# A change to a kernel

A Trainium2 kernel in Tile for eight cores. Each change is traced through the code before it is run; then its result is given, and at the end why.

## The inputs

From the reference program:

~~~python
D_MODEL = 1024
BATCH = 1
SEQ = 512
DEPTH = 1
DEC_BATCH = 1
DEC_SEQ = 1024
PAST_LEN = 128
GRID_W = 64
HEAD_DIM = 64
RMS_EPS = 1e-6
NEG_INF = -1e30
NA_HEADS = 8
NA_WIN_ROWS = 8
NA_WIN_COLS = 16
NA_COL_BLOCK = 16
NA_KEY_COLS = NA_COL_BLOCK + NA_WIN_COLS
DIFF_HEADS = 4
DIFF_Q_BLOCK = 128
DIL_PAIRS = ((128, 1), (512, 4), (2048, 16))
DIL_GROUPS = 3
DIL_HEADS = 4
DIL_Q_BLOCK = 64
A_W = NA_HEADS * HEAD_DIM
B_QK = DIFF_HEADS * 2 * HEAD_DIM
B_W = DIFF_HEADS * 2 * HEAD_DIM
C_QKV = DIL_GROUPS * DIL_HEADS * HEAD_DIM
C_W = DIL_HEADS * HEAD_DIM
N_BRANCH = 3
IN_SPLITS = (A_W, A_W, A_W, A_W, B_QK, B_QK, B_W, B_W, C_QKV, C_QKV, C_QKV, C_W, N_BRANCH * D_MODEL)
IN_WIDTH = 4 * A_W + 2 * B_QK + 2 * B_W + 3 * C_QKV + C_W + N_BRANCH * D_MODEL
kernel_name = 'hybrid_natten_diff_dilated_encoder'
_drawn_inputs = setup_float32
def setup_float32(seed: int = 0) -> dict:
    key = jax.random.key(0)
    ks = jax.random.split(key, 13)
    f32 = jnp.float32
    nrm = lambda k_, shape: jax.random.normal(k_, shape, dtype=f32)
    return {
        'x_prompt': nrm(ks[0], (BATCH, SEQ, D_MODEL)),
        'x_sample': nrm(ks[1], (DEC_BATCH, DEC_SEQ, D_MODEL)),
        'g_norm': 1.0 + 0.05 * nrm(ks[2], (DEPTH, D_MODEL)),
        'w_in': nrm(ks[3], (DEPTH, D_MODEL, IN_WIDTH)) * D_MODEL ** -0.5,
        'b_gate': 0.1 * nrm(ks[4], (DEPTH, N_BRANCH, D_MODEL)),
        'rpb': 0.1 * nrm(ks[5], (DEPTH, NA_HEADS, 2 * NA_WIN_ROWS - 1, 2 * NA_WIN_COLS - 1)),
        'lam_qk': 0.1 * nrm(ks[6], (DEPTH, 4, HEAD_DIM)),
        'g_diff': 1.0 + 0.05 * nrm(ks[7], (DEPTH, 2 * HEAD_DIM)),
        'w_br_a': nrm(ks[8], (DEPTH, A_W, D_MODEL)) * A_W ** -0.5,
        'w_br_b': nrm(ks[9], (DEPTH, B_W, D_MODEL)) * B_W ** -0.5,
        'w_br_c': nrm(ks[10], (DEPTH, C_W, D_MODEL)) * C_W ** -0.5,
        'w_out': nrm(ks[11], (DEPTH, D_MODEL, D_MODEL)) * D_MODEL ** -0.5,
        'g_final': 1.0 + 0.05 * nrm(ks[12], (D_MODEL,)),
    }
def setup_float32(seed=0):
    import zlib
    import numpy as np
    out = dict(_drawn_inputs(seed))
    spreads = {}
    factors = {'b_gate': 5.637, 'rpb': 8.0, 'g_diff': 4.317}
    for name, (base, spread) in spreads.items():
        noise = np.random.default_rng([zlib.crc32(name.encode()), seed]).standard_normal(out[name].shape)
        drawn = base * np.exp(spread * noise) if base else spread * noise
        out[name] = __import__('jax').numpy.asarray(drawn.astype(out[name].dtype))
    for name, factor in factors.items():
        out[name] = (out[name] * factor).astype(out[name].dtype)
    return out
def setup_inputs():
    return {k: jnp.asarray(v).astype(jnp.bfloat16) for k, v in setup_float32(0).items()}
~~~

## The kernel

This version passes the check below. Parts that the changes do not touch are left out, as marked.

~~~python
import numpy as np
import ml_dtypes
import concourse.bass as bass
from concourse import mybir
from concourse.libnrt import PhysicalAddress
from concourse.replica_groups import get_dma_mask_from_physical, logical_to_physical_core_id
BF = mybir.dt.bfloat16
F32 = mybir.dt.float32
F16 = mybir.dt.float16
AF = mybir.ActivationFunctionType
ALU = mybir.AluOpType
AX = mybir.AxisListType
GROUP = [list(range(8))]
NEG = -1e30
LAM_INIT = 0.2
EPS = 1e-6
def input_shard_spec():
    ax = ("core_a", "core_b", "hbm")
    return {"x_prompt": (None, ax, None), "x_sample": (None, ax, None)}
def _slopes(n):
    return 2.0 ** (-8.0 * np.arange(1, n + 1) / n)
def _table_b():
    out = np.zeros((8, 128, 1792), np.float16)
    a = np.arange(128)[:, None]
    f = np.arange(1792)[None, :]
    for c in range(8):
        out[c] = -_slopes(4)[c // 2] * np.abs(2 * a + (c % 2) - (f - 768))
    return out
# ... lines 29 to 43 left out
A_KINDS = ((0, 0, 8, 16), (0, 12, 0, 16), (8, 12, 4, 16))
A_NK = (256, 384, 384)
A_OFF = (0, 256, 640)
# ... lines 47 to 51 left out
        k0 = 4 if kind == 2 else 0
        nr = A_NK[kind] // 32
        for ci, (cb, ks) in enumerate(((0, 0), (1, 8), (3, 32))):
# ... lines 55 to 65 left out
def _sel_a():
    out = np.zeros((128, 8, 128), np.float32)
    for cb, ks in enumerate((0, 8, 24, 32)):
        for b2 in range(2):
            for rr in range(2):
                for j in range(32):
                    out[64 * rr + ks + j, cb * 2 + b2, 32 * (2 * b2 + rr) + j] = 1.0
    return out.astype(ml_dtypes.bfloat16)
C_QA, C_K0, C_KA, C_ZA, C_KB, C_QB, C_Q1, C_Q0, C_K1, C_K2, C_ZC, C_Q2, C_ZB, C_VB, C_V0, C_VA, C_V1, C_V2 = (
    0, 64, 128, 192, 256, 384, 512, 576, 640, 704, 768, 832, 896, 1024, 1152, 1216, 1280, 1344)
NW = 1408
def kernel(tc, ins, outs):
    nc = tc.nc
    spool = tc.sbuf_pool(name="const", bufs=1)
    wpool = tc.sbuf_pool(name="work", bufs=2)
    ppool = tc.psum_pool(name="ps", bufs=1)
    dpool = tc.tile_pool(name="dr", bufs=1, space=bass.MemoryType.DRAM)
    with spool as sp, wpool as wp, ppool as pp, dpool as dp:
        _body(tc, nc, ins, outs, sp, wp, pp, dp)
def _body(tc, nc, ins, outs, sp, wp, pp, dp):
    V, S, G, T, Y = nc.vector, nc.scalar, nc.gpsimd, nc.tensor, nc.sync
    load = {"v": 0.0, "s": 0.0}
    def evac(out, in_, n, scale=None, fast=False):
        cv = n * (0.6 if fast else 1.1) + 80
        cs = n * 0.87 + 110
        if load["v"] + cv <= load["s"] + cs:
            load["v"] += cv
            if scale is None:
                return V.tensor_copy(out, in_)
            return V.tensor_scalar_mul(out, in_, scale)
        load["s"] += cs
        if scale is None:
            return S.copy(out, in_)
        return S.activation(out, in_, AF.Copy, scale=scale)
    def mm_ps(shape, name, dt=F32):
        return pp.tile(shape, dt, name=name, tag="mm", bufs=2)
    with tc.block(schedule_with_timeline_sim=True):
        eps = sp.tile([128, 1], F32, name="eps")
        V.memset(eps[:], EPS)
        S.activation(eps[:], eps[:], AF.Square)
        xs = sp.tile([128, 1024], BF, name="xs", tag="xs")
        xp = sp.tile([64, 1024], BF, name="xp", tag="xp")
        Y.dma_start(out=xs[:], in_=ins["x_sample"][0])
        Y.dma_start(out=xp[:], in_=ins["x_prompt"][0])
        gn = sp.tile([128, 8], BF, name="gn")
        S.dma_start(out=gn[:], in_=ins["g_norm"][0].rearrange("(k p) -> p k", p=128))
        ident = sp.tile([128, 128], BF, name="ident")
        idt = nc.inline_tensor(np.eye(128, dtype=ml_dtypes.bfloat16), "idt")
        S.dma_start(out=ident[:], in_=idt[:, :])
        lq = sp.tile([128, 4, 64], BF, name="lq")
        S.dma_start(out=lq[:], in_=ins["lam_qk"][0:1].rearrange("o a b -> o (a b)").to_broadcast([128, 256]).rearrange("p (a b) -> p a b", a=4))
        gd = sp.tile([128, 1], BF, name="gd")
        S.dma_start(out=gd[:], in_=ins["g_diff"][0].rearrange("(p o) -> p o", o=1))
        bg = sp.tile([24, 128], BF, name="bg")
        S.dma_start(out=bg[:], in_=ins["b_gate"][0].rearrange("b (k p) -> (b k) p", p=128))
# ... lines 121 to 125 left out
        w1 = sp.tile([128, 8, 1024], BF, name="w1", tag="big3")
        w2 = sp.tile([128, 8, NW - 1024], BF, name="w2", tag="w2")
        def wc(k, col, n):
            return w1[:, k, col:col + n] if col < 1024 else w2[:, k, col - 1024:col - 1024 + n]
        def ldw(col, off, n, reg, mul):
            Y.dma_start(out=wc(slice(None), col, n), in_=win[:, :, bass.ds(reg * mul + off, n)])
        oc = lambda base, g: base + g * 256
        tabB = sp.tile([128, 1792], F16, name="tabB")
# ... lines 134 to 136 left out
        tabC = sp.tile([128, 1152], F32, name="tabC")
        tcc_ = nc.inline_tensor(_table_c(), "tabC_c")
        bias = sp.tile([128, 3, 1024], BF, name="biasA")
        selA = sp.tile([128, 8, 128], BF, name="selA", tag="selA")
        gfb = sp.tile([128, 1024], BF, name="gfb")
        mhalf = sp.tile([128, 1], F32, name="mhalf")
        V.memset(mhalf[:], -0.5)
        giS = sp.tile([128, 8, 128], BF, name="giS", tag="mTs")
        giP = sp.tile([128, 8, 64], BF, name="giP", tag="mTp")
        hS = sp.tile([128, 8, 1024], BF, name="hS", tag="big1")
        hP = sp.tile([128, 8, 512], BF, name="hP", tag="big2")
        id2 = sp.tile([128, 128], BF, name="id2")
        V.tensor_scalar_mul(id2[:], ident[:], 2.0)
        gnf = sp.tile([128, 8], F32, name="gnf")
        V.tensor_copy(gnf[:], gn[:])
        for (xt, n, gi) in ((xs, 128, giS), (xp, 64, giP)):
            ss = wp.tile([128, 1], F32, name="ss0")
            jk = wp.tile([128, 1024], BF, name="jk")
            if n == 64:
                S.activation(jk[0:n, :], xt[:], AF.Square, scale=1.0 / 32, accum_out=ss[0:n, :])
                V.tensor_scalar_add(ss[0:n, :], ss[0:n, :], EPS)
            else:
                V.tensor_tensor_reduce(out=jk[0:n, :], in0=xt[:], in1=xt[:], op0=ALU.mult, op1=ALU.add, scale=1.0 / 1024, scalar=EPS, accum_out=ss[0:n, :])
            rs = wp.tile([128, 1], F32, name="rs0")
            G.tensor_tensor(rs[0:n, :], ss[0:n, :], mhalf[0:n, :], op=ALU.pow)
            dg = wp.tile([128, 128], BF, name="dg")
            V.tensor_scalar_mul(dg[0:n, 0:n], ident[0:n, 0:n], rs[0:n, :])
            for kh in range(2):
                pt = pp.tile([128, 4, n], F32, name="pt0", tag="T", bufs=2)
                for k in range(4):
                    T.matmul(pt[:, k, :], xt[:, (4 * kh + k) * 128:(4 * kh + k + 1) * 128], dg[0:n, 0:n], start=True, stop=True)
                if kh == 0 or n == 64:
                    V.tensor_tensor(gi[:, 4 * kh:4 * kh + 4, :], pt[:], gnf[:, 4 * kh:4 * kh + 4].unsqueeze(2).to_broadcast([128, 4, n]), op=ALU.mult)
                else:
                    for k in range(4):
                        S.activation(gi[:, 4 + k, :], pt[:, k, :], AF.Copy, scale=gnf[:, 4 + k:5 + k])
        with tc.collective(replica_groups=GROUP, shared_outs=[hS[:], hP[:]], sems=3) as cc:
            for sem, ht, gi, ks in ((cc.sems[0], hS, giS, slice(0, 4)), (cc.sems[1], hS, giS, slice(4, 8)), (cc.sems[2], hP, giP, slice(0, 8))):
                inc = cc.remote_dma_broadcast_einops(ht[:, ks, :], gi[:, ks, :], remote_sem=sem, repeat="R p k t -> S p k (R t)")
                cc.wait_inc(sem, inc, acquire=[ht[:, ks, :]])
        warm = pp.tile([128, 512], F32, name="warm", tag="O", bufs=1)
        for _ in range(8):
            T.matmul(warm[:], giS[:, 0, :], giS[:, 0:4, :], start=True, stop=True)
        xrs = sp.tile([128, 1024], BF, name="xrs", tag="xs")
        xrp = sp.tile([128, 512], BF, name="xrp", tag="xp")
        for t in (selA[0:1, 0, 0:1], bias[0:1, 0, 0:1], gfb[0:1, 0:1], xrs[0:1, 0:1], xrs[64:65, 0:1], xrp[0:1, 0:1], xrp[32:33, 0:1], xrp[64:65, 0:1], xrp[96:97, 0:1]):
            G.tensor_copy(t, hS[0:1, 7, 0:1])
        V.tensor_copy(tabC[0:1, 0:1], hS[0:1, 0, 0:1])
        V.tensor_copy(tabB[0:1, 0:1], hS[0:1, 0, 0:1])
# ... lines 186 to 207 left out
        def tables_c():
            Y.dma_start(out=selA[:], in_=sA[:, :, :])
            Y.dma_start(out=bias[:], in_=mk[:, :, :])
        def tables():
            for r in range(8):
                G.dma_start(out=ub[r * 16:(r + 1) * 16, :, :], in_=band[:, :, 7 - r:23 - r, :].rearrange("p c a b -> p c (a b)"))
            for kind in range(3):
                n = A_NK[kind]
                o = 0 if kind == 2 else 128
                bv = bias[:, :, A_OFF[kind]:A_OFF[kind] + n]
                G.tensor_tensor(bv, bv, ub[:, :, o:o + n], op=ALU.add)
        ub = sp.tile([128, 3, 512], BF, name="ub", tag="recvs")
        sA = nc.inline_tensor(_sel_a(), "selA_c")
        band = sp.tile([16, 3, 23, 32], BF, name="band", tag="tg")
        def band_build():
            z = wp.tile([1, 640], BF, name="z640", bufs=1)
            V.memset(z[:], 0.0)
            rpd = dp.tile([1, 640], BF, name="rpd")
            S.dma_start(out=rpd[:], in_=z[:])
            flip = wp.tile([16, 16], BF, name="flip", bufs=1)
# ... lines 228 to 231 left out
            br = wp.tile([16, 15, 48], BF, name="br", bufs=1)
            S.dma_start(out=br[:], in_=bass.AP(tensor=rpd[:].tensor, offset=rpd[:].offset + 64 - 16, ap=[[1, 16], [31, 15], [1, 48]]))
            V.memset(band[:], 0.0)
            for lo, hi in ((0, 10), (10, 15)):
                pf = mm_ps([128, 480], "pfl")
                n = (hi - lo) * 48
                T.matmul(pf[0:16, 0:n], flip[:], br[:, lo:hi, :].rearrange("p a b -> p (a b)"), start=True, stop=True)
                pv = pf[0:16, 0:n].rearrange("p (a b) -> p a b", b=48)
                for ci in range(3):
                    V.tensor_copy(band[:, ci, 4 + lo:4 + hi, :], pv[:, :, 16 - 8 * ci:48 - 8 * ci])
        lprod = sp.tile([128, 2, 64], F32, name="lprod")
        lsum = sp.tile([128, 2], F32, name="lsum")
        V.tensor_tensor(lprod[:], lq[:, 0:4:2, :], lq[:, 1:4:2, :], op=ALU.mult)
        V.tensor_reduce(lsum[:], lprod[:], axis=AX.X, op=ALU.add)
        lexp = sp.tile([128, 2], F32, name="lexp")
        S.activation(lexp[:], lsum[:], AF.Exp)
        nlam = sp.tile([128, 1], F32, name="nlam")
        V.tensor_tensor(nlam[:], lexp[:, 1:2], lexp[:, 0:1], op=ALU.subtract)
        V.tensor_scalar_add(nlam[:], nlam[:], -LAM_INIT)
        gdf = sp.tile([128, 1], F32, name="gdf")
        V.tensor_scalar_mul(gdf[:], gd[:], 0.5 * (1.0 - LAM_INIT))
        bgf = sp.tile([128, 24], F32, name="bgf")
        pbg = pp.tile([128, 24], BF, name="pbg", tag="T", bufs=2)
        T.transpose(pbg[:], bg[:], ident[0:24, 0:24])
        V.tensor_scalar_mul(bgf[:], pbg[:], 0.5)
        sqk = sp.tile([128, 1], F32, name="sqk")
        V.memset(sqk[0:64, :], 0.125)
        V.memset(sqk[64:128, :], 1.0)
        class Seq:
            pass
        seqs = []
        for nm in ("s", "p"):
            q = Seq()
            q.nm = nm
            q.L = 1024 if nm == "s" else 512
            q.h = hS if nm == "s" else hP
            q.per = q.L // 8
            q.own = q.L // 2
# ... lines 270 to 272 left out
        def h_all(q, k, t0, n):
            return q.h[:, k, t0:t0 + n]
        def h_own(q, k, a0, n):
            return q.h[:].rearrange("p k (a two) -> p k a two", two=2)[:, k, a0:a0 + n, bass.ds(par, 1)]
        def silu(out, ps, n, p0, p1):
            th = wp.tile([128, 512], F32, name="th")
            S.activation(th[p0:p1, 0:n], ps, AF.Tanh, scale=0.5)
            V.scalar_tensor_tensor(out, th[p0:p1, 0:n], 1.0, ps, op0=ALU.add, op1=ALU.mult)
            load["v"] += n * 1.1 + 80
            load["s"] += n * 0.87 + 110
        def project(q):
            nm = q.nm
            L, own = q.L, q.own
            pack = sp.tile([128, 8 * L], BF, name="pack" + nm, tag="pack" + nm)
            pad = sp.tile([128, 4 * own], BF, name="pad" + nm)
            at = [0]
            def take(n):
                at[0] += n
                return pack[:, at[0] - n:at[0]]
            q.qak0, q.kb, q.zz = take(L), take(L), take(L)
            q.k12 = take(own)
            lo0 = at[0]
            q.qb1, q.q2p, q.q0p = take(own), take(own), take(own)
            q.zb = take(own)
            q.qb0, q.ka, q.q1p = pad[:, 0:own], pad[:, own:3 * own], pad[:, 3 * own:4 * own]
            for z in (pad[64:128, 0:own], pack[0:64, lo0:lo0 + own], pad[64:128, own:4 * own], pack[0:64, lo0 + own:lo0 + 3 * own]):
                G.tensor_copy(z[0:1, 0:1], giS[0:1, 7, 0:1])
                G.memset(z, 0.0)
            q.vb0 = take(2 * L).rearrange("p (b f) -> p b f", f=256)
            q.va = sp.tile([128, L], BF, name="va" + nm)[:].rearrange("p (g c f) -> p g c f", c=4, f=64)
            def t_all(col, fn):
                for t0 in range(0, q.L, 512):
                    ps = mm_ps([128, 512], "pj")
                    for k in range(8):
                        T.matmul(ps[:], wc(k, col, 128), h_all(q, k, t0, 512), start=(k == 0), stop=(k == 7))
                    fn(ps, t0, 512)
            def t_own(col, fn):
                n = q.own
                ps = mm_ps([128, 512], "pj")
                for k in range(8):
                    T.matmul(ps[:, 0:n], wc(k, col, 128), h_own(q, k, 0, n), start=(k == 0), stop=(k == 7))
                fn(ps, 0, n)
            def f_kaza(ps, t0, n):
                evac(q.ka[0:64, t0:t0 + n], ps[0:64, 0:n], n)
                silu(q.zz[64:128, t0:t0 + n], ps[64:128, 0:n], n, 64, 128)
            def f_zcq2(ps, t0, n):
                silu(q.zz[0:64, 0:n], ps[0:64, 0:n], n, 0, 64)
                evac(q.q2p[64:128, 0:n], ps[64:128, 0:n], n, 0.125)
            def f_qb(ps, t0, n):
                evac(q.qb0[0:64, 0:n], ps[0:64, 0:n], n, 0.125)
                evac(q.qb1[64:128, 0:n], ps[64:128, 0:n], n, 0.125)
            def f_q10(ps, t0, n):
                evac(q.q1p[0:64, 0:n], ps[0:64, 0:n], n, 0.125)
                evac(q.q0p[64:128, 0:n], ps[64:128, 0:n], n, 0.125)
            nb1 = q.own // 256
            q.nb1 = nb1
            q.v1 = sp.tile([128, 2 * nb1, 64], BF, name="v1" + nm)
            nu = q.own // 128
            q.nu = nu
            q.v2 = sp.tile([128, nu, 64], BF, name="v2" + nm)
            def proj_c12():
                t_own(C_K1, lambda ps, t0, n: evac(q.k12[:], ps[:, 0:n], n))
                t_own(C_ZC, f_zcq2)
                t_own(C_Q1, f_q10)
                vt = wp.tile([128, 512], BF, name="vt", tag="hn", bufs=2)
                t_own(C_V1, lambda ps, t0, n: evac(vt[:, 0:n], ps[:, 0:n], n))
                pt = pp.tile([128, 2 * nb1 + nu, 128], BF, name="ptv", tag="T", bufs=2)
                for c in range(2):
                    for b in range(nb1):
                        T.transpose(pt[:, c * nb1 + b, :], vt[:, 0:q.own].rearrange("p (m two) -> p m two", two=2)[:, b * 128:(b + 1) * 128, c], ident[:])
                for u in range(nu):
                    T.transpose(pt[:, 2 * nb1 + u, :], vt[:, 0:q.own].rearrange("p (n u) -> p n u", u=nu)[:, :, u], ident[:])
                evac(q.v1[:], pt[:, 0:2 * nb1, 0:64], 128 * nb1, fast=True)
                evac(q.v2[:], pt[:, 2 * nb1:, 64:128], 64 * nu, fast=True)
            def proj_qak0():
                t_all(C_QA, lambda ps, t0, n: evac(q.qak0[:].rearrange("p (b r c) -> p r b c", b=4, c=16)[:, t0 // 64:t0 // 64 + 8],
                                                   ps[:].rearrange("p (r b c) -> p r b c", b=4, c=16), n, sqk[:]))
            def proj_v():
                for b in range(q.L // 128):
                    ps = mm_ps([128, 256], "pv")
                    for k in range(8):
                        T.matmul(ps[:], h_all(q, k, b * 128, 128), wc(k, C_VB, 256), start=(k == 0), stop=(k == 7))
                    evac(q.vb0[:, b, :], ps[:], 256)
            def proj_qb():
                t_own(C_QB, f_qb)
                t_all(C_KB, lambda ps, t0, n: evac(q.kb[:, t0:t0 + n], ps[:, 0:n], n))
            def proj_zb():
                t_own(C_ZB, lambda ps, t0, n: silu(q.zb[:], ps[:, 0:n], n, 0, 128))
            def proj_a():
                t_all(C_KA, f_kaza)
                ng = q.rows // 4
                for cb in range(4):
                    ps = mm_ps([128, ng, 64], "pv")
                    for b2 in range(2):
                        T.matmul(ps[:], selA[:, cb * 2 + b2, :], q.vb0[:, b2::2, 192:256], start=(b2 == 0), stop=(b2 == 1))
                    evac(q.va[:, :, cb, :], ps[:], 64 * ng)
            q.proj_c12, q.proj_qak0, q.proj_v, q.proj_qb, q.proj_zb, q.proj_a = proj_c12, proj_qak0, proj_v, proj_qb, proj_zb, proj_a
        def softmax(ps, n, tab, m_out, l_out):
            s = wp.tile([128, 1024], F32, name="s", bufs=3)
            V.tensor_tensor_reduce(out=s[:, 0:n], in0=ps, in1=tab, op0=ALU.add, op1=ALU.max, scale=1.0, scalar=-3e38, accum_out=m_out)
            load["v"] += n * 1.05 + 130
            nmx = wp.tile([128, 1], F32, name="nmx", bufs=4)
            V.tensor_scalar_mul(nmx[:], m_out, -1.0)
            P = wp.tile([128, 1024], BF, name="P", bufs=3)
            S.activation(P[:, 0:n], s[:, 0:n], AF.Exp, bias=nmx[:], accum_out=l_out)
            load["s"] += n * 0.87 + 230
            return P
        def transp(P, n):
            nch = n // 128
            pt = pp.tile([128, 8, 128], BF, name="pt", tag="T", bufs=2)
            for j in range(nch):
                T.transpose(pt[:, j, :], P[:, j * 128:(j + 1) * 128], ident[:])
            PT = wp.tile([128, 8, 128], BF, name="PT", bufs=2)
            evac(PT[:, 0:nch, :], pt[:, 0:nch, :], n, fast=True)
            return PT
        def stages(q):
            q.hw = q.own // 8
            q.stage = sp.tile([128, 8, 3 * q.hw], BF, name="stage" + q.nm)
            q.recv = sp.tile([128, 8, 3 * q.hw], BF, name="recv" + q.nm, tag="recv" + q.nm)
            G.tensor_copy(q.stage[0:1, 0, 2 * q.hw:2 * q.hw + 1], giS[0:1, 7, 0:1])
            G.memset(q.stage[0:64, :, 2 * q.hw:3 * q.hw], 0.0)
        def unit(dst, ql, kr, n, tab, vs):
            ps = pp.tile([128, 512], F32, name="sc", tag="S", bufs=3)
            T.matmul(ps[:, 0:n], ql, kr, start=True, stop=True)
            P = softmax(ps[:, 0:n], n, tab, dst[:, 64:65], dst[:, 65:66])
            PT = transp(P, n)
            o = pp.tile([128, 64], F32, name="o", tag="O", bufs=1)
            for j in range(n // 128):
                T.matmul(o[:], PT[:, j, :], vs[j], start=(j == 0), stop=(j == n // 128 - 1))
            evac(dst[:, 0:64], o[:], 64)
        def attend_c12(q):
            nm = q.nm
            q.og = sp.tile([128, 3, q.nb, 66], F32, name="og" + nm)
            o1 = sp.tile([128, 2 * q.nb1, 66], F32, name="o1" + nm)
            o2 = sp.tile([128, q.nu, 66], F32, name="o2" + nm)
            for c in range(2):
                qv = q.q1p.rearrange("p (m two) -> p m two", two=2)[:, :, c]
                kv = q.k12.rearrange("p (m two) -> p m two", two=2)[:, :, c]
                n = q.own // 2
                for b in range(q.nb1):
                    c0 = 512 + 128 - 128 * b
                    unit(o1[:, c * q.nb1 + b, :], qv[:, b * 128:(b + 1) * 128], kv, n, tabC[:, c0:c0 + n],
                         [q.v1[:, c * q.nb1 + j, :] for j in range(q.nb1)])
            t2 = 896 if nm == "s" else 1024
            for u in range(q.nu):
                uv = lambda t: t.rearrange("p (n u) -> p n u", u=q.nu)[:, :, u]
                unit(o2[:, u, :], uv(q.q2p), uv(q.k12), 128, tabC[:, t2:t2 + 128], [q.v2[:, u, :]])
            d1 = dp.tile([q.own, 66], F32, name="d1" + nm)
            d2 = dp.tile([q.own, 66], F32, name="d2" + nm)
            for c in range(2):
                Y.dma_start(out=d1[:].rearrange("(b p two) f -> two p b f", two=2, p=128)[c], in_=o1[:, c * q.nb1:(c + 1) * q.nb1, :])
            Y.dma_start(out=d2[:].rearrange("(n u) f -> n u f", u=q.nu), in_=o2[:])
            Y.dma_start(out=q.og[:, 1, :, :], in_=d1[:].rearrange("(b p) f -> p b f", p=128))
            Y.dma_start(out=q.og[:, 2, :, :], in_=d2[:].rearrange("(b p) f -> p b f", p=128))
        def attend_c0(q):
            for i in range(q.nb):
                lo, hi = max(0, 256 * i - 128), min(q.L, 256 * i + 384)
                c0 = lo - (256 * i - 128)
                unit(q.og[:, 0, i, :], q.q0p[:, i * 128:(i + 1) * 128], q.qak0.rearrange("p (b r c) -> p r b c", b=4, c=16)[:, lo // 64:hi // 64], hi - lo, tabC[:, c0:c0 + hi - lo],
                     [q.vb0[:, j, 128:192] for j in range(lo // 128, hi // 128)])
        def merge_c(q):
            nm, nb, og = q.nm, q.nb, q.og
            M = wp.tile([128, 4], F32, name="cM")
            V.tensor_reduce(M[:, 0:nb], og[:, :, :, 64].rearrange("p g b -> p b g"), axis=AX.X, op=ALU.max)
            d = wp.tile([128, 3, 4], F32, name="cd")
            for g in range(3):
                V.tensor_tensor(d[:, g, 0:nb], og[:, g, :, 64], M[:, 0:nb], op=ALU.subtract)
            e = wp.tile([128, 3, 4], F32, name="ce")
            S.activation(e[:, :, 0:nb], d[:, :, 0:nb], AF.Exp)
            el = wp.tile([128, 3, 4], F32, name="cel")
            V.tensor_tensor(el[:, :, 0:nb], e[:, :, 0:nb], og[:, :, :, 65], op=ALU.mult)
            den = wp.tile([128, 4], F32, name="cden")
            V.tensor_reduce(den[:, 0:nb], el[:, :, 0:nb].rearrange("p g b -> p b g"), axis=AX.X, op=ALU.add)
            V.reciprocal(den[:, 0:nb], den[:, 0:nb])
            V.tensor_scalar_mul(den[:, 0:nb], den[:, 0:nb], 0.5)
            y = wp.tile([128, 4, 64], F32, name="cy")
            t = wp.tile([128, 4, 64], F32, name="ct")
            yb = sp.tile([128, nb, 128], BF, name="cyb" + nm)
            G.memset(yb[:, :, 64:128], 0.0)
            for g in range(3):
                V.tensor_tensor(e[:, g, 0:nb], e[:, g, 0:nb], den[:, 0:nb], op=ALU.mult)
                V.tensor_tensor((y if g == 0 else t)[:, 0:nb, :], og[:, g, :, 0:64], e[:, g, 0:nb].unsqueeze(2).to_broadcast([128, nb, 64]), op=ALU.mult)
                if g:
                    V.tensor_tensor((y if g == 1 else yb)[:, 0:nb, 0:64], y[:, 0:nb, :], t[:, 0:nb, :], op=ALU.add)
            load["v"] += 2500
            pt = pp.tile([128, 4, 128], BF, name="ptc", tag="T", bufs=2)
            for i in range(nb):
                T.transpose(pt[:, i, :], yb[:, i, :], ident[:])
            V.tensor_tensor(q.stage[0:64, :, q.hw:2 * q.hw], pt[0:64, 0:nb, :].rearrange("p b (s a) -> p (b s) a", a=q.hw),
                            q.zz[0:64, 0:q.own].rearrange("p (s a) -> p s a", a=q.hw), op=ALU.mult)
        yas = [sp.tile([128, 128], BF, name="ya%d" % i) for i in range(2)]
        yat = [0]
        for y in yas:
            G.memset(y[:, 0:64], 0.0)
        def attend_a(q):
            for kind, q0, k0 in (((1, 0, 0), (2, 8, 4)) if q.nm == "s" else ((0, 0, 0),)):
                n = A_NK[kind]
                nr = n // 32
                for cb in range(4):
                    ks = (0, 8, 24, 32)[cb]
                    ci = (0, 1, 1, 2)[cb]
                    ps = pp.tile([128, 512], F32, name="sc", tag="S", bufs=3)
                    ql = q.qak0[:, cb * q.rows * 16 + q0 * 16:cb * q.rows * 16 + q0 * 16 + 128]
                    kr = q.ka.rearrange("p (r c) -> p r c", c=64)[:, k0:k0 + nr, ks:ks + 32]
                    T.matmul(ps[:, 0:n], ql, kr, start=True, stop=True)
                    st = wp.tile([128, 4], F32, name="sta", bufs=4)
                    P = softmax(ps[:, 0:n], n, bias[:, ci, A_OFF[kind]:A_OFF[kind] + n], st[:, 0:1], st[:, 1:2])
                    PT = transp(P, n)
                    V.reciprocal(st[:, 2:3], st[:, 1:2])
                    V.tensor_scalar_mul(st[:, 2:3], st[:, 2:3], 0.5)
                    o = pp.tile([128, 64], F32, name="o", tag="O", bufs=1)
                    for j in range(n // 128):
                        T.matmul(o[:], PT[:, j, :], q.va[:, k0 // 4 + j, cb, :], start=(j == 0), stop=(j == n // 128 - 1))
                    y = yas[yat[0] % 2]
                    yat[0] += 1
                    evac(y[:, 64:128], o[:], 64, st[:, 2:3])
                    pt = pp.tile([128, 128], BF, name="pta", tag="T", bufs=2)
                    T.transpose(pt[:], y[:], ident[:])
                    zin = q.zz[64:128, :].rearrange("p (r c) -> p r c", c=64)[:, q0:q0 + 8, cb * 16:cb * 16 + 16]
                    hw = q.hw
                    if q.nm == "s":
                        dst = q.stage[64:128, q0 // 2:q0 // 2 + 4, hw:3 * hw].rearrange("p s (w c) -> p s w c", c=64)[:, :, :, cb * 16:cb * 16 + 16]
                        V.tensor_tensor(dst, pt[64:128, :].rearrange("p (s w c) -> p s w c", w=2, c=16), zin.rearrange("p (s w) c -> p s w c", w=2), op=ALU.mult)
                    else:
                        dst = q.stage[64:128, :, hw + cb * 16:hw + cb * 16 + 16]
                        V.tensor_tensor(dst, pt[64:128, :].rearrange("p (s c) -> p s c", c=16), zin, op=ALU.mult)
                    load["v"] += 500
        def attend_b(q, before_gate):
            L = q.L
            before_gate()
            for i in range(q.nb):
                st = wp.tile([128, 16], F32, name="stb", bufs=3)
                ss = []
                pss = {}
                for hf in range(L // 512):
                    for m in range(2):
                        ps = pp.tile([128, 512], F32, name="sc", tag="S", bufs=3)
                        pss[m, hf] = ps
                        T.matmul(ps[:], (q.qb0, q.qb1)[m][:, i * 128:(i + 1) * 128], q.kb[:, hf * 512:hf * 512 + 512], start=True, stop=True)
                        if hf == 0:
                            ss.append(wp.tile([128, 1024], F32, name="s", bufs=3))
                        f0 = 768 - 256 * i + hf * 512
                        V.tensor_tensor_reduce(out=ss[m][:, hf * 512:hf * 512 + 512], in0=ps[:], in1=tabB[:, f0:f0 + 512], op0=ALU.add, op1=ALU.max,
                                               scale=1.0, scalar=(-3e38 if hf == 0 else st[:, m:m + 1]), accum_out=st[:, m + 2 * hf:m + 2 * hf + 1])
                        load["v"] += 680
                mo = 2 * (L // 512 - 1)
                V.tensor_scalar_mul(st[:, 4:6], st[:, mo:mo + 2], -1.0)
                Ps = []
                for m in range(2):
                    P = wp.tile([128, 1024], BF, name="P", bufs=3)
                    S.activation(P[:, 0:L], ss[m][:, 0:L], AF.Exp, bias=st[:, 4 + m:5 + m], accum_out=st[:, 6 + m:7 + m])
                    load["s"] += L * 0.87 + 230
                    Ps.append(P)
                V.reciprocal(st[:, 8:10], st[:, 6:8])
                V.scalar_tensor_tensor(st[:, 10:11], st[:, 6:7], nlam[:], st[:, 9:10], op0=ALU.mult, op1=ALU.mult)
                W = wp.tile([128, 1024], BF, name="W", bufs=2)
                V.scalar_tensor_tensor(W[:, 0:L], Ps[1][:, 0:L], st[:, 10:11], Ps[0][:, 0:L], op0=ALU.mult, op1=ALU.add)
                load["v"] += L * 1.1 + 400
                PT = transp(W, L)
                o = pp.tile([128, 128], F32, name="ob", tag="O", bufs=1)
                for j in range(L // 128):
                    T.matmul(o[:], PT[:, j, :], q.vb0[:, j, 0:128], start=(j == 0), stop=(j == L // 128 - 1))
                sq = wp.tile([128, 128], F32, name="sq")
                V.tensor_scalar_mul(st[:, 14:15], st[:, 8:9], 128 ** -0.5)
                S.activation(sq[:], o[:], AF.Square, scale=st[:, 14:15], accum_out=st[:, 11:12])
                V.tensor_scalar_add(st[:, 12:13], st[:, 11:12], EPS)
                G.tensor_tensor(st[:, 12:13], st[:, 12:13], mhalf[:], op=ALU.pow)
                V.tensor_tensor(st[:, 13:14], st[:, 12:13], st[:, 8:9], op=ALU.mult)
                y = wp.tile([128, 128], BF, name="yb")
                evac(y[:], o[:], 128, st[:, 13:14])
                pt = pp.tile([128, 128], BF, name="ptb", tag="T", bufs=2)
                T.transpose(pt[:], y[:], ident[:])
                nd = 128 // q.hw
                V.scalar_tensor_tensor(q.stage[:, i * nd:(i + 1) * nd, 0:q.hw], pt[:].rearrange("p (s a) -> p s a", a=q.hw), gdf[:],
                                       q.zb[:, i * 128:(i + 1) * 128].rearrange("p (s a) -> p s a", a=q.hw), op0=ALU.mult, op1=ALU.mult)
        def exchange(q):
            with tc.collective(replica_groups=GROUP, shared_outs=[q.recv[:]], sems=1) as cc:
                (r,) = cc.sems
                inc = cc.remote_dma_broadcast_einops(q.recv[:], q.stage[:], remote_sem=r, rearrange="R p S f -> S p R f")
                cc.wait_inc(r, inc, acquire=[q.recv[:]])
            hw = q.hw
            q.a2 = sp.tile([128, 4, 2 * hw], BF, name="a2" + q.nm)
            q.c2 = sp.tile([128, 4, hw], BF, name="c2" + q.nm)
            for e in range(2):
                half = slice(64 * e, 64 * e + 64)
                Y.dma_start(out=q.a2[half, :, :], in_=q.recv[64:128, e::2, hw:3 * hw])
                Y.dma_start(out=q.c2[half, :, :], in_=q.recv[0:64, 4 * e:4 * e + 4, hw:2 * hw])
        gall = sp.tile([128, 8, 192], BF, name="gall")
        tg = sp.tile([128, 24, 192], BF, name="tg", tag="tg")
        def gates():
            V.tensor_copy(gall[:, :, 0:128].rearrange("p k (two a) -> p k a two", two=2), giS[:].rearrange("p k (a two) -> p k a two", two=2))
            V.tensor_copy(gall[:, :, 128:192].rearrange("p k (two a) -> p k a two", two=2), giP[:].rearrange("p k (a two) -> p k a two", two=2))
            wgx = sp.tile([128, 4, 8, 256], BF, name="wgx", tag="big1")
            for c in range(24):
                ps = mm_ps([128, 192], "pg")
                if c % 2 == 0:
                    if 6 <= c < 14:
                        wg = wgx[:, c // 2 - 3]
                    else:
                        wg = wp.tile([128, 8, 256], BF, name="wg", bufs=3)
                    if c < 6:
                        G.tensor_copy(wg[0:1, 0, 0:1], qs.kb[0:1, 0:1])
                    Y.dma_start(out=wg[:], in_=win[:, :, 6656 + c * 128:6656 + c * 128 + 256])
                for k in range(8):
                    T.matmul(ps[:], wg[:, k, (c % 2) * 128:(c % 2) * 128 + 128], gall[:, k, :], start=(k == 0), stop=(k == 7))
                S.activation(tg[:, c, :], ps[:], AF.Tanh, bias=bgf[:, c:c + 1], scale=0.5)
        def branches(q, wa, wb):
            hw = q.hw
            n = 2 * hw
            g0 = 0 if q.nm == "s" else 128
            per = 4
            mT = q.mT = sp.tile([128, 8, n], BF, name="mT" + q.nm, tag="mT" + q.nm)
            for grp in range(8 // per):
                pa = pp.tile([128, per, n], F32, name="pa", tag="S", bufs=3)
                pc = pp.tile([128, per, n], F32, name="pc", tag="S", bufs=3)
                pb = pp.tile([128, per, n], F32, name="pb", tag="S", bufs=3)
                for jj in range(per):
                    d = (grp * per + jj) * 128
                    for r in range(4):
                        T.matmul(pa[:, jj, :], wa[:, r, d:d + 128], q.a2[:, r, :].rearrange("p (a two) -> p two a", two=2), start=(r == 0), stop=(r == 3))
                    for r in range(2):
                        T.matmul(pc[:, jj, :], wa[:, 4 + r, d:d + 128], q.c2[:, 2 * r:2 * r + 2, :], start=(r == 0), stop=(r == 1))
                for jj in range(per):
                    d = (grp * per + jj) * 128
                    for h in range(4):
                        T.matmul(pb[:, jj, :], wb[:, h, d:d + 128], q.recv[:, 2 * h:2 * h + 2, 0:hw], start=(h == 0), stop=(h == 3))
                ms = []
                for bi, pz in enumerate((pa, pb, pc)):
                    mt = wp.tile([128, per, n], BF, name="mg%d" % bi)
                    V.scalar_tensor_tensor(mt[:], tg[:, bi * 8 + grp * per:bi * 8 + grp * per + per, g0:g0 + n], 1.0, pz[:], op0=ALU.add, op1=ALU.mult)
                    ms.append(mt)
                V.tensor_tensor(ms[0][:], ms[0][:], ms[1][:], op=ALU.add)
                V.tensor_tensor(mT[:, grp * per:(grp + 1) * per, :], ms[0][:], ms[2][:], op=ALU.add)
        def output(q, wo, gfb, gfp, xrs, xrp):
            n = 2 * q.hw
            mT = q.mT
            ssf = wp.tile([128, 4], F32, name="ssf")
            jk = wp.tile([128, 1024], BF, name="jk")
            xg = wp.tile([128, 512], F32, name="th")
            cs = (slice(0, 512), slice(512, 1024))
            def square(hf, ps):
                S.activation(jk[0:n, cs[hf]], ps, AF.Square, scale=1.0 / 32, accum_out=ssf[0:n, hf:hf + 1])
            def rstd():
                V.scalar_tensor_tensor(ssf[0:n, 2:3], ssf[0:n, 0:1], 4 * EPS, ssf[0:n, 1:2], op0=ALU.add, op1=ALU.add)
                G.tensor_tensor(ssf[0:n, 3:4], ssf[0:n, 2:3], mhalf[0:n, :], op=ALU.pow)
            if q.nm == "s":
                fo = sp.tile([128, 1024], BF, name="fos", tag="selA")
                for hf in range(2):
                    ps = mm_ps([128, 512], "pw")
                    T.matmul(ps[:], id2[:], xrs[:, cs[hf]], start=True, stop=False)
                    for k in range(8):
                        T.matmul(ps[:], mT[:, k, :], wo[:, k, cs[hf]], start=False, stop=(k == 7))
                    square(hf, ps[:])
                    if hf == 0:
                        V.tensor_tensor(xg[:], ps[:], gfb[:, cs[0]], op=ALU.mult)
                rstd()
                S.activation(fo[:, cs[0]], xg[:], AF.Copy, scale=ssf[:, 3:4])
                V.scalar_tensor_tensor(fo[:, cs[1]], ps[:], ssf[:, 3:4], gfb[:, cs[1]], op0=ALU.mult, op1=ALU.mult)
            else:
                fo = sp.tile([128, 512], BF, name="fop", tag="recvs")
                pw = mm_ps([128, 512], "pw")
                pz = [pw[64 * hf:64 * hf + 64, :] for hf in range(2)]
                for hf in range(2):
                    T.matmul(pz[hf], id2[:, 64 * hf:64 * hf + 64], xrp[:], start=True, stop=False)
                for k in range(8):
                    for hf in range(2):
                        T.matmul(pz[hf], mT[:, k, :], wo[:, k, cs[hf]], start=False, stop=(k == 7))
                S.activation(jk[:, cs[0]], pw[:], AF.Square, scale=1.0 / 32, accum_out=ssf[:, 0:1])
                for hf in range(2):
                    V.tensor_copy(ssf[64 * hf:64 * hf + 64, 1:2], ssf[64 - 64 * hf:128 - 64 * hf, 0:1])
                V.scalar_tensor_tensor(ssf[:, 2:3], ssf[:, 0:1], 4 * EPS, ssf[:, 1:2], op0=ALU.add, op1=ALU.add)
                G.tensor_tensor(ssf[:, 3:4], ssf[:, 2:3], mhalf[:], op=ALU.pow)
                V.tensor_tensor(xg[:, 0:256], pw[:, 256:512], gfp[:, 256:512], op=ALU.mult)
                V.scalar_tensor_tensor(fo[:, 0:256], pw[:, 0:256], ssf[:, 3:4], gfp[:, 0:256], op0=ALU.mult, op1=ALU.mult)
                S.activation(fo[:, 256:512], xg[:, 0:256], AF.Copy, scale=ssf[:, 3:4])
            return fo
        def deliver():
            quarters = [slice(256 * c, 256 * c + 256) for c in range(4)]
            evs = sp.tile([128, 8, 1024], BF, name="evs", tag="big1")
            evp = sp.tile([128, 8, 512], BF, name="evp", tag="packp")
            with tc.collective(replica_groups=GROUP, shared_outs=[evs[:], evp[:]], sems=6) as cc:
                for q in (qs, qp):
                    fo = fos if q is qs else output(q, *big[2:])
                    if q is qs:
                        parts = [(lambda r, c=c: evs[:, r, c], fo[:, c], sem) for c, sem in zip(quarters, cc.sems)]
                    else:
                        parts = [(lambda r, h=h: evp[h, r, :], fo[h, :], sem) for h, sem in ((slice(0, 64), cc.sems[4]), (slice(64, 128), cc.sems[5]))]
                    for arm in tc.SwitchCoreId([mybir.EngineType.Pool]):
                        rank = arm.logical % 8
                        phys = [logical_to_physical_core_id(arm.logical - rank + c, arm.node_id_4) for c in range(8)]
                        to = PhysicalAddress.from_phys(phys[0], node_id=arm.node_id_4)
                        masks = [get_dma_mask_from_physical(p, phys[0]) for p in phys]
                        arrive = sum(bin(m).count("1") for m in masks[1:])
                        for ev, src, sem in parts:
                            if rank:
                                cc.remote_dma(ev(rank), src, remote_sem=sem, pid=to.pnc, routing_id=to.rid, dma_engine_mask=masks[rank])
                        if rank == 0:
                            if q is qs:
                                cc.wait_entry_barrier(synchronizes=[])
                            for ev, src, sem in parts:
                                cc.wait_inc(sem, arrive, acquire=[ev(slice(1, 8))])
                    S.copy((evs if q is qs else evp)[:, 0, :], fo[:])
                    with tc.If(pid == 0):
                        if q is qs:
                            out = outs[1][0].rearrange("(r a two) d -> two a r d", r=8, two=2)
                            for c in quarters:
                                for two in range(2):
                                    Y.dma_start(out=out[two][:, :, c], in_=evs[two * 64:(two + 1) * 64, :, c])
                        else:
                            out = outs[0][0].rearrange("(r a two) (hf d) -> hf two a r d", r=8, two=2, hf=2)
                            for hf in range(2):
                                for two in range(2):
                                    o = 64 * hf + two * 32
                                    Y.dma_start(out=out[hf, two], in_=evp[o:o + 32, :, :])
        def big_weights():
            wa = sp.tile([128, 6, 1024], BF, name="wa", tag="big3")
            Y.dma_start(out=wa[:, 0:4, :], in_=ins["w_br_a"][0].rearrange("(k p) c -> p k c", p=128))
            for e in range(2):
                Y.dma_start(out=wa[64 * e:64 * e + 64, 4:6, :], in_=ins["w_br_c"][0, 128 * e:128 * e + 128, :].rearrange("(k p) c -> p k c", p=64))
            wb = sp.tile([128, 4, 1024], BF, name="wb", tag="big2")
            Y.dma_start(out=wb[:], in_=ins["w_br_b"][0].rearrange("(k p) c -> p k c", p=128))
            wo = sp.tile([128, 8, 1024], BF, name="wo", tag="packs")
            V.tensor_copy(wo[0:1, 0, 0:1], tg[0:1, 6, 0:1])
            Y.dma_start(out=wo[:], in_=ins["w_out"][0].rearrange("(k p) c -> p k c", p=128))
            Y.dma_start(out=gfb[:], in_=ins["g_final"].rearrange("(o d) -> o d", o=1).to_broadcast([128, 1024]))
            gfp = sp.tile([128, 512], BF, name="gfp", tag="w2")
            for hf in range(2):
                Y.dma_start(out=gfp[64 * hf:64 * hf + 64, :], in_=ins["g_final"][hf * 512:hf * 512 + 512].rearrange("(o d) -> o d", o=1).to_broadcast([64, 512]))
            src = ins["x_sample"][0].rearrange("(a two) d -> two a d", two=2)
            for two in range(2):
                Y.dma_start(out=xrs[two * 64:two * 64 + 64, :], in_=src[two])
            src = ins["x_prompt"][0].rearrange("(a two) (hf d) -> hf two a d", two=2, hf=2)
            for hf in range(2):
                for two in range(2):
                    Y.dma_start(out=xrp[64 * hf + two * 32:64 * hf + two * 32 + 32, :], in_=src[hf, two])
            return wa, wb, wo, gfb, gfp, xrs, xrp
        qs, qp = seqs
        stages(qs)
        stages(qp)
        project(qs)
        project(qp)
        qs.proj_qb()
        tables_c()
        band_build()
        tables()
        qs.proj_v()
        attend_b(qs, qs.proj_zb)
        qs.proj_c12()
        attend_c12(qs)
        qs.proj_qak0()
        attend_c0(qs)
        qs.proj_a()
        attend_a(qs)
        qp.proj_qb()
        qp.proj_v()
        merge_c(qs)
        exchange(qs)
        qp.proj_c12()
        attend_c12(qp)
        attend_b(qp, qp.proj_zb)
        qp.proj_qak0()
        qp.proj_a()
        attend_a(qp)
        attend_c0(qp)
        merge_c(qp)
        exchange(qp)
        gates()
        big = big_weights()
        branches(qs, *big[0:2])
        fos = output(qs, *big[2:])
        branches(qp, *big[0:2])
    deliver()
~~~

## The check

Each version is built for the chip and then run in the instruction-level simulator with its race detector on. The run must end, and the outputs must be finite and agree with the reference within bounds. A version can fail by a data race, a semaphore race, a deadlock, NaN or inf, wrong values, a read of memory that it has not written, or a refusal by the build. The simulator fills memory that was never written with NaN and refuses most reads of bytes that still belong to an earlier tile. Tile gives a tile its slot at its first write; tiles of one tag take their slots in the order in which the code first writes them, while other ready work may be reordered; a deadlock over slots is found when the kernel is built.

## Change 1, to the kernel above

~~~diff
--- before.py
+++ after.py
@@ -174,9 +174,9 @@
             for sem, ht, gi, ks in ((cc.sems[0], hS, giS, slice(0, 4)), (cc.sems[1], hS, giS, slice(4, 8)), (cc.sems[2], hP, giP, slice(0, 8))):
                 inc = cc.remote_dma_broadcast_einops(ht[:, ks, :], gi[:, ks, :], remote_sem=sem, repeat="R p k t -> S p k (R t)")
                 cc.wait_inc(sem, inc, acquire=[ht[:, ks, :]])
-        warm = pp.tile([128, 512], F32, name="warm", tag="O", bufs=1)
+        obank = pp.tile([128, 4, 128], F32, name="obank", tag="O", bufs=1)
         for _ in range(8):
-            T.matmul(warm[:], giS[:, 0, :], giS[:, 0:4, :], start=True, stop=True)
+            T.matmul(obank[:].rearrange("p a b -> p (a b)"), giS[:, 0, :], giS[:, 0:4, :], start=True, stop=True)
         xrs = sp.tile([128, 1024], BF, name="xrs", tag="xs")
         xrp = sp.tile([128, 512], BF, name="xrp", tag="xp")
         for t in (selA[0:1, 0, 0:1], bias[0:1, 0, 0:1], gfb[0:1, 0:1], xrs[0:1, 0:1], xrs[64:65, 0:1], xrp[0:1, 0:1], xrp[32:33, 0:1], xrp[64:65, 0:1], xrp[96:97, 0:1]):
@@ -257,6 +257,17 @@
         sqk = sp.tile([128, 1], F32, name="sqk")
         V.memset(sqk[0:64, :], 0.125)
         V.memset(sqk[64:128, :], 1.0)
+        ring = {"o": 0, "t": 0}
+        def o_slot(w):
+            ring["o"] += 1
+            return obank[:, ring["o"] % 4, 0:w]
+        tbank = [pp.tile([128, 8, 128], BF, name="tbank%d" % i, tag="T", bufs=2) for i in range(2)]
+        def t_slot(n):
+            if n > 4:
+                ring["t"] += ring["t"] % 2
+            at = ring["t"] % 4
+            ring["t"] += 2 if n > 4 else 1
+            return tbank[at // 2][:, 4 * (at % 2):4 * (at % 2) + n, :]
         class Seq:
             pass
         seqs = []
@@ -336,7 +347,7 @@
                 t_own(C_Q1, f_q10)
                 vt = wp.tile([128, 512], BF, name="vt", tag="hn", bufs=2)
                 t_own(C_V1, lambda ps, t0, n: evac(vt[:, 0:n], ps[:, 0:n], n))
-                pt = pp.tile([128, 2 * nb1 + nu, 128], BF, name="ptv", tag="T", bufs=2)
+                pt = t_slot(2 * nb1 + nu)
                 for c in range(2):
                     for b in range(nb1):
                         T.transpose(pt[:, c * nb1 + b, :], vt[:, 0:q.own].rearrange("p (m two) -> p m two", two=2)[:, b * 128:(b + 1) * 128, c], ident[:])
@@ -379,7 +390,7 @@
             return P
         def transp(P, n):
             nch = n // 128
-            pt = pp.tile([128, 8, 128], BF, name="pt", tag="T", bufs=2)
+            pt = t_slot(nch)
             for j in range(nch):
                 T.transpose(pt[:, j, :], P[:, j * 128:(j + 1) * 128], ident[:])
             PT = wp.tile([128, 8, 128], BF, name="PT", bufs=2)
@@ -396,10 +407,10 @@
             T.matmul(ps[:, 0:n], ql, kr, start=True, stop=True)
             P = softmax(ps[:, 0:n], n, tab, dst[:, 64:65], dst[:, 65:66])
             PT = transp(P, n)
-            o = pp.tile([128, 64], F32, name="o", tag="O", bufs=1)
+            o = o_slot(64)
             for j in range(n // 128):
-                T.matmul(o[:], PT[:, j, :], vs[j], start=(j == 0), stop=(j == n // 128 - 1))
-            evac(dst[:, 0:64], o[:], 64)
+                T.matmul(o, PT[:, j, :], vs[j], start=(j == 0), stop=(j == n // 128 - 1))
+            evac(dst[:, 0:64], o, 64)
         def attend_c12(q):
             nm = q.nm
             q.og = sp.tile([128, 3, q.nb, 66], F32, name="og" + nm)
@@ -455,7 +466,7 @@
                 if g:
                     V.tensor_tensor((y if g == 1 else yb)[:, 0:nb, 0:64], y[:, 0:nb, :], t[:, 0:nb, :], op=ALU.add)
             load["v"] += 2500
-            pt = pp.tile([128, 4, 128], BF, name="ptc", tag="T", bufs=2)
+            pt = t_slot(4)
             for i in range(nb):
                 T.transpose(pt[:, i, :], yb[:, i, :], ident[:])
             V.tensor_tensor(q.stage[0:64, :, q.hw:2 * q.hw], pt[0:64, 0:nb, :].rearrange("p b (s a) -> p (b s) a", a=q.hw),
@@ -480,22 +491,22 @@
                     PT = transp(P, n)
                     V.reciprocal(st[:, 2:3], st[:, 1:2])
                     V.tensor_scalar_mul(st[:, 2:3], st[:, 2:3], 0.5)
-                    o = pp.tile([128, 64], F32, name="o", tag="O", bufs=1)
+                    o = o_slot(64)
                     for j in range(n // 128):
-                        T.matmul(o[:], PT[:, j, :], q.va[:, k0 // 4 + j, cb, :], start=(j == 0), stop=(j == n // 128 - 1))
+                        T.matmul(o, PT[:, j, :], q.va[:, k0 // 4 + j, cb, :], start=(j == 0), stop=(j == n // 128 - 1))
                     y = yas[yat[0] % 2]
                     yat[0] += 1
-                    evac(y[:, 64:128], o[:], 64, st[:, 2:3])
-                    pt = pp.tile([128, 128], BF, name="pta", tag="T", bufs=2)
-                    T.transpose(pt[:], y[:], ident[:])
+                    evac(y[:, 64:128], o, 64, st[:, 2:3])
+                    pt = t_slot(1)[:, 0, :]
+                    T.transpose(pt, y[:], ident[:])
                     zin = q.zz[64:128, :].rearrange("p (r c) -> p r c", c=64)[:, q0:q0 + 8, cb * 16:cb * 16 + 16]
                     hw = q.hw
                     if q.nm == "s":
                         dst = q.stage[64:128, q0 // 2:q0 // 2 + 4, hw:3 * hw].rearrange("p s (w c) -> p s w c", c=64)[:, :, :, cb * 16:cb * 16 + 16]
-                        V.tensor_tensor(dst, pt[64:128, :].rearrange("p (s w c) -> p s w c", w=2, c=16), zin.rearrange("p (s w) c -> p s w c", w=2), op=ALU.mult)
+                        V.tensor_tensor(dst, pt[64:128].rearrange("p (s w c) -> p s w c", w=2, c=16), zin.rearrange("p (s w) c -> p s w c", w=2), op=ALU.mult)
                     else:
                         dst = q.stage[64:128, :, hw + cb * 16:hw + cb * 16 + 16]
-                        V.tensor_tensor(dst, pt[64:128, :].rearrange("p (s c) -> p s c", c=16), zin, op=ALU.mult)
+                        V.tensor_tensor(dst, pt[64:128].rearrange("p (s c) -> p s c", c=16), zin, op=ALU.mult)
                     load["v"] += 500
         def attend_b(q, before_gate):
             L = q.L
@@ -529,21 +540,21 @@
                 V.scalar_tensor_tensor(W[:, 0:L], Ps[1][:, 0:L], st[:, 10:11], Ps[0][:, 0:L], op0=ALU.mult, op1=ALU.add)
                 load["v"] += L * 1.1 + 400
                 PT = transp(W, L)
-                o = pp.tile([128, 128], F32, name="ob", tag="O", bufs=1)
+                o = o_slot(128)
                 for j in range(L // 128):
-                    T.matmul(o[:], PT[:, j, :], q.vb0[:, j, 0:128], start=(j == 0), stop=(j == L // 128 - 1))
+                    T.matmul(o, PT[:, j, :], q.vb0[:, j, 0:128], start=(j == 0), stop=(j == L // 128 - 1))
                 sq = wp.tile([128, 128], F32, name="sq")
                 V.tensor_scalar_mul(st[:, 14:15], st[:, 8:9], 128 ** -0.5)
-                S.activation(sq[:], o[:], AF.Square, scale=st[:, 14:15], accum_out=st[:, 11:12])
+                S.activation(sq[:], o, AF.Square, scale=st[:, 14:15], accum_out=st[:, 11:12])
                 V.tensor_scalar_add(st[:, 12:13], st[:, 11:12], EPS)
                 G.tensor_tensor(st[:, 12:13], st[:, 12:13], mhalf[:], op=ALU.pow)
                 V.tensor_tensor(st[:, 13:14], st[:, 12:13], st[:, 8:9], op=ALU.mult)
                 y = wp.tile([128, 128], BF, name="yb")
-                evac(y[:], o[:], 128, st[:, 13:14])
-                pt = pp.tile([128, 128], BF, name="ptb", tag="T", bufs=2)
-                T.transpose(pt[:], y[:], ident[:])
+                evac(y[:], o, 128, st[:, 13:14])
+                pt = t_slot(1)[:, 0, :]
+                T.transpose(pt, y[:], ident[:])
                 nd = 128 // q.hw
-                V.scalar_tensor_tensor(q.stage[:, i * nd:(i + 1) * nd, 0:q.hw], pt[:].rearrange("p (s a) -> p s a", a=q.hw), gdf[:],
+                V.scalar_tensor_tensor(q.stage[:, i * nd:(i + 1) * nd, 0:q.hw], pt.rearrange("p (s a) -> p s a", a=q.hw), gdf[:],
                                        q.zb[:, i * 128:(i + 1) * 128].rearrange("p (s a) -> p s a", a=q.hw), op0=ALU.mult, op1=ALU.mult)
         def exchange(q):
             with tc.collective(replica_groups=GROUP, shared_outs=[q.recv[:]], sems=1) as cc:
@@ -728,17 +739,17 @@
         merge_c(qs)
         exchange(qs)
         qp.proj_c12()
-        attend_c12(qp)
-        attend_b(qp, qp.proj_zb)
         qp.proj_qak0()
         qp.proj_a()
+        attend_c12(qp)
+        gates()
+        big = big_weights()
+        branches(qs, *big[0:2])
+        fos = output(qs, *big[2:])
+        attend_b(qp, qp.proj_zb)
         attend_a(qp)
         attend_c0(qp)
         merge_c(qp)
         exchange(qp)
-        gates()
-        big = big_weights()
-        branches(qs, *big[0:2])
-        fos = output(qs, *big[2:])
         branches(qp, *big[0:2])
     deliver()
~~~

### Trace

1. The hunks, in the diff's order.
 - `warm` becomes `obank` [128,4,128] F32, tag "O", bufs=1. The eight warm-up matmuls write all of it.
 - New `ring`, `o_slot`, `t_slot`, and two `tbank` tiles [128,8,128] BF on tag "T", bufs=2.
 - `proj_c12`: `ptv` becomes `t_slot(2 * nb1 + nu)`.
 - `transp`: `pt` becomes `t_slot(nch)`.
 - `unit`: `o` becomes `o_slot(64)`.
 - `merge_c`: `ptc` becomes `t_slot(4)`.
 - `attend_a`: `o_slot(64)` and `t_slot(1)[:, 0, :]`.
 - `attend_b`: `o_slot(128)` and `t_slot(1)[:, 0, :]`.
 - Main order: `qp.proj_qak0()` and `qp.proj_a()` move before `attend_c12(qp)`. `gates()`, `big_weights()`, `branches(qs)` and `output(qs)` move ahead of `attend_b(qp, qp.proj_zb)`. Among the tags touched: big1, big2, big3, packs, w2, selA, tg, mm, S, th.

2. PSUM space. `obank` is 4*128*4 = 2048 bytes, one bank. Each `tbank` is 8*128*2 = 2048 bytes, one bank. The tags hold O 1, T 2, mm 2, S 3, which is 8 banks of 8. It fits exactly as before.

3. `t_slot` by hand. With t=0, n=8: at=0, `tbank[0][:, 0:8, :]`, t=2. Then n=1: at=2, `tbank[1][:, 0:1, :]`, t=3. Then n=8: the odd count rounds t to 4, at=0, `tbank[0]`, t=6. Then n=3: at=2, `tbank[1][:, 0:3]`, t=7; then n=3: at=3, `tbank[1][:, 4:7]`. For n above 4, `at` is always 0 or 2, so the offset is 0 and 8 blocks fit. `ptv` is 2*2+4 = 8 for s (own 512) and 2*1+2 = 4 for p (own 256); the slice `pt[:, 2 * nb1:, 64:128]` ends at n because the returned view has n blocks. No access leaves the tile.

4. Is tag "T" starved by the permanent `tbank` tiles? Earlier users are `pt0` and `pbg`, both written and read before the first `t_slot` call. After that no tile takes tag "T": every later user calls `t_slot`. On "O" likewise, `obank` is the only tile. No wait for a release of `tbank` or `obank` arises there.

5. `o_slot` with start=True in a shared bank. The Trainium skill's PSUM page says a `first_mm` matmul clears the written-bits of the whole 2 KiB bank in its quadrants, without clearing data. A group is endangered if another group's start falls between its own matmuls. In `unit` the loop `T.matmul(o, PT[:, j, :], vs[j], ...)` runs with one `PT`, written by one evac, so its matmuls become ready together, and they are traced consecutively. Finished sums keep their data when a neighbour's start clears bits. A scheduler interleaving of two groups is excluded: the slots are slices of one tile, and two TensorE instructions on one bank of it get queue order, whatever their columns.

6. Does a read of one slot collide with a matmul into another? All slots are slices of one tile, and accesses by two engines to one bank within a tensor are serialized by the dependency tracking. The same covers the halves of a `tbank`. Transposes do not accumulate, so cleared bits do them no harm. This closes.

7. Shapes of the new views. `pt = t_slot(1)[:, 0, :]` is [128,128]; `pt[64:128].rearrange("p (s w c) ...")` with w=2, c=16 gives s=4, as before. `o_slot(128)` is [128,128] F32, 512 bytes inside the bank.

8. Moved projections. `qp.proj_a()` reads `selA`, `q.vb0[:, b2::2, 192:256]`, and w1 through `C_KA`; `qp.proj_v()` ran earlier. `f_kaza` writes `zz[64:128]` and `f_zcq2` writes `zz[0:64]`, so they do not overlap. `fos` on tag "selA" now follows the last selA read in `qp.proj_a`. This is sound.

9. `gates()` earlier. `wgx` takes "big1" from hS; all qs projections come before. `tg` takes "tg" from `band`, whose readers are done in `tables()`. `wo` takes "packs" after the last pack-s reads, `merge_c(qs)` and the `qs.kb` marker. `gfp` takes "w2"; the columns still needed are checked next.

10. Which projection of qp still runs after `big_weights()`? `attend_b(qp, qp.proj_zb)` begins with `before_gate()`, which is `t_own(C_ZB, ...)`. C_ZB = 896, so `wc(k, 896, 128)` is `w1[:, k, 896:1024]`, entirely in w1 and not in w2. The moving operand is `h_own(q, k, 0, n)`, a view of hP. So 8 matmuls read w1 and hP after, in code order, `wa` has been written on tag "big3" and `wb` on tag "big2". Both tags are in `sp` with bufs=1.

11. What happens to those slots? `wa` gets its slot at its first write, the `Y.dma_start(out=wa[:, 0:4, :], ...)`, and only once w1 is released. A release depends on all accessors of the tile, the 8 matmuls of `proj_zb` among them. So the `wa` load waits for `proj_zb`, and so does the `wb` load through hP. Can `proj_zb` simply be scheduled ahead of the load? It has no data dependency on `wa`, so this must be tested at its PSUM tile.

12. The PSUM tile of `proj_zb` is `mm_ps([128, 512], "pj")`, tag "mm", bufs=2. own = 256 for qp, so one tile. Users of "mm" just before it, in code order: 24 `pg` tiles from `gates()`, then two `pw` tiles in `output(qs)` (hf 0 and 1). Tiles of a tag are first written in code order, so `pj` is written third after pw0 and pw1 and needs the slot of pw0 or of pw1.
 - pw0 may be first written early, by `T.matmul(ps[:], id2[:], xrs[:, cs[hf]], start=True, stop=False)`, which needs only xrs and id2. That takes a slot and does not free it.
 - pw0 is freed after its 8 matmuls with `mT[:, k, :]` and the readers `square` and `V.tensor_tensor(xg[:], ...)`; pw1 too has 8 matmuls with `mT[:, k, :]`.
 - `mT` is written in `branches(qs)` from `pa`, `pb`, `pc`, whose matmuls read `wa[:, r, d:d + 128]` and `wb[:, h, d:d + 128]`.
 - `wa` waits for w1 to be released, which waits for the matmuls into `pj`.

13. The cycle: pj → release of pw0 or pw1 → mT → branches(qs) → wa → release of w1 → matmuls into pj. wb and hP close a second one. Before the change `proj_zb` came ahead of `gates()`, so `pj` preceded pw0 in the "mm" order and nothing closed a loop. No reordering frees it, since the order within "mm" is fixed and two buffers are both held by the `pw` tiles.

14. Could it instead be a read of foreign bytes? That would need w1's slot to pass to `wa` before its last reader; the release depends on every accessor, so the slot does not pass. The remaining moved block, `attend_a(qp)`, `attend_c0(qp)`, `merge_c(qp)`, reads packp and pad, which `big_weights` does not take.

15. Weighing. The slot cycle holds on every schedule and is met while the kernel is built. The shared accumulation bank of step 5 is no fault. The forecast is a deadlock over slots, with w1/hP on one side and the "mm" tag on the other.

Verdict before the run: it deadlocks (chance of passing: 4 in 100).

### Result

The version deadlocked.

~~~text
concourse.bass_interp.DeadlockException: Deadlock detected!
Tile wa_1675 (needed by I-1676, InstDMACopy from kernel.py::700) is waiting for a slot of tag 'big3' of pool 'const' (bufs=1); all of that tag's slots are held by w1_127.
Tile wb_1679 (needed by I-1680, InstDMACopy from kernel.py::704) is waiting for a slot of tag 'big2' of pool 'const' (bufs=1); all of that tag's slots are held by hP_141.
Tile pj_1828 (needed by I-1829, InstMatmult from kernel.py::324) is waiting for a slot of tag 'mm' of pool 'ps' (bufs=2); all of that tag's slots are held by pw_1801, pw_1813.
If the tiles on a line above must be live at the same time, raise bufs= for their tag or give some of them another tag.
Core 0, ins I-1698, InstMatmult from kernel.py::603 deadlocked waiting for instruction I-1676, InstDMACopy from kernel.py::700 to complete in instruction I-1698
Core 0, ins I-1699, InstMatmult from kernel.py::603 deadlocked waiting for instruction I-1676, InstDMACopy from kernel.py::700 to complete in instruction I-1699
Core 0, ins I-1699, InstMatmult from kernel.py::603 deadlocked waiting for instruction I-1698, InstMatmult from kernel.py::603 to start in instruction I-1699
Core 0, ins I-1700, InstMatmult from kernel.py::603 deadlocked waiting for instruction I-1699, InstMatmult from kernel.py::603 to start in instruction I-1700
Core 0, ins I-1702, InstMatmult from kernel.py::605 deadlocked waiting for instruction I-1677, InstDMACopy from kernel.py::702 to complete in instruction I-1702
Core 0, ins I-1702, InstMatmult from kernel.py::605 deadlocked waiting for instruction I-1678, InstDMACopy from kernel.py::702 to complete in instruction I-1702
Core 0, ins I-1702, InstMatmult from kernel.py::605 deadlocked waiting for instruction I-1698, InstMatmult fro
~~~

## Why change 1 failed

Another version passed the same check. Against the failing version:

~~~diff
--- before.py
+++ after.py
@@ -739,16 +739,16 @@
         merge_c(qs)
         exchange(qs)
         qp.proj_c12()
+        attend_c12(qp)
+        attend_b(qp, qp.proj_zb)
         qp.proj_qak0()
         qp.proj_a()
-        attend_c12(qp)
+        attend_a(qp)
+        attend_c0(qp)
         gates()
         big = big_weights()
         branches(qs, *big[0:2])
         fos = output(qs, *big[2:])
-        attend_b(qp, qp.proj_zb)
-        attend_a(qp)
-        attend_c0(qp)
         merge_c(qp)
         exchange(qp)
         branches(qp, *big[0:2])
~~~

The new order calls `gates()`, `big_weights()`, `branches(qs, ...)` and `output(qs, ...)` before `attend_b(qp, qp.proj_zb)`. The last reader of w1 and hP is therefore written after the tiles that replace them. `proj_zb` runs `t_own(C_ZB, ...)`. With C_ZB = 896 it reads `w1[:, k, 896:1024]` and, through `h_own`, hP.

The message prints the loop. `wa_1675` waits for 'big3', held by `w1_127`, and `wb_1679` waits for 'big2', held by `hP_141`. `pj_1828` waits for 'mm' (bufs=2), held by `pw_1801` and `pw_1813`. The two `pw` tiles of `output(qs)` are freed only after matmuls on `mT`, which needs `branches(qs)`, which needs `wa` and `wb`: I-1698 waits for I-1676. w1 and hP are freed only after the matmuls into `pj`.

The deciding rule is the settled one that tiles of one tag are first written in code order, together with release after every accessor. The same tags stand in the passing kernel, where `attend_b(qp, qp.proj_zb)` came before `gates()`.

The repair moves `attend_b(qp, qp.proj_zb)`, `attend_a(qp)` and `attend_c0(qp)` ahead of `gates()`. Of these only `attend_b`, through `proj_zb`, reads w1 and hP. `qp.proj_qak0()` and `qp.proj_a()` were already ahead of `gates()` and now follow `attend_b`. No reader of w1 or hP then follows `big_weights()`, so the loop is removed, not hidden.

On a chip. The build stops while the instructions are being ordered, so no program exists and nothing reaches a chip.

The trace in hindsight. The forecast was right. Steps 10 to 13 decided it: 896 to 1024 lies in w1, the `pj` tile comes third after two `pw` tiles on a two-slot tag, and both loops close. The message names exactly these tiles.



Step 5 rests on the queue order of two TensorE instructions on one bank of one tile. The passing version keeps `obank` and the same `o_slot` calls, so it rests on that order too. Its pass shows values within bounds in the order simulated; other orders, and the chip, are not run. The result settles that the permanent `tbank` and `obank` tiles are not among the slots the message lists as waited for. Nothing in steps 10 to 13 depends on left-out lines.

To carry over. When a block that allocates replacement tiles on single-slot tags is moved earlier, list every later reader of the tiles it replaces, including ones reached through a callback such as `before_gate()`. Then check whether such a reader needs a slot of another tag that the moved block holds until the replacement has arrived.
